# A change to a kernel

A Trainium2 kernel in raw Bass. Each change is traced through the code before it is run; then its result is given, and at the end why.

## The inputs

From the reference program:

~~~python
D_MODEL = 1024
BATCH = 1
SEQ = 512
DEPTH = 1
MIX_WIDTH = D_MODEL
ATTN_WIDTH = D_MODEL // 2
HGRN_WIDTH = MIX_WIDTH - ATTN_WIDTH
DIFF_HEADS = 4
DIFF_VDIM = ATTN_WIDTH // DIFF_HEADS
DIFF_QK = DIFF_VDIM // 2
Q_BLOCK = 128
HGRN_HEADS = 4
HGRN_DIM = HGRN_WIDTH // HGRN_HEADS
HGRN_CHUNK = 64
PEER_HEADS = 8
N_KEYS = 128
N_EXPERTS = N_KEYS * N_KEYS
PEER_TOPK = 16
PEER_QDIM = 256
PEER_QHALF = PEER_QDIM // 2
PEER_TOKEN_BLOCK = 128
N_MOD = 6
EPS = 1e-6
SPLIT_SIZES = [DIFF_HEADS * 2 * DIFF_QK, DIFF_HEADS * 2 * DIFF_QK, ATTN_WIDTH,
               HGRN_WIDTH, HGRN_WIDTH, HGRN_WIDTH, HGRN_WIDTH]
IN_COLS = sum(SPLIT_SIZES)
SPLIT_POINTS = [int(v) for v in np.cumsum(SPLIT_SIZES)[:-1]]
kernel_name = "hybrid_diffattn_hgrn2_peer_block"
_drawn_inputs = setup_inputs
def setup_inputs(seed: int = 0) -> dict:
    key = jax.random.key(seed)
    ks = jax.random.split(key, 20)
    f32 = jnp.float32
    D = D_MODEL
    nrm = lambda k, shp, s: jax.random.normal(k, shp, f32) * s
    gain = lambda k, shp: 1.0 + 0.02 * jax.random.normal(k, shp, f32)
    return {
        "x": nrm(ks[0], (BATCH, SEQ, D), 1.0),
        "c": nrm(ks[1], (BATCH, D), 1.0),
        "w_ada": nrm(ks[2], (DEPTH, D, N_MOD * D), 0.5 * D ** -0.5),
        "b_ada": nrm(ks[3], (DEPTH, N_MOD * D), 0.02),
        "g_pre_mix": gain(ks[4], (DEPTH, D)),
        "g_post_mix": gain(ks[5], (DEPTH, D)),
        "g_pre_ffn": gain(ks[6], (DEPTH, D)),
        "g_post_ffn": gain(ks[7], (DEPTH, D)),
        "w_in": nrm(ks[8], (DEPTH, D, IN_COLS), D ** -0.5),
        "lam_qk": nrm(ks[9], (DEPTH, 4, DIFF_QK), 0.1),
        "g_diff_sub": gain(ks[10], (DEPTH, DIFF_VDIM)),
        "lb_theta": nrm(ks[11], (DEPTH + 1, HGRN_WIDTH), 0.1),
        "g_hgrn_out": gain(ks[12], (DEPTH, HGRN_DIM)),
        "w_out": nrm(ks[13], (DEPTH, MIX_WIDTH, D), MIX_WIDTH ** -0.5),
        "w_pq": nrm(ks[14], (DEPTH, D, PEER_HEADS * PEER_QDIM), D ** -0.5),
        "sub_keys": nrm(ks[15], (DEPTH, PEER_HEADS, 2, N_KEYS, PEER_QHALF), PEER_QHALF ** -0.5),
        "expert_u": nrm(ks[16], (DEPTH, N_EXPERTS, D), D ** -0.5),
        "expert_v": nrm(ks[17], (DEPTH, N_EXPERTS, D), D ** -0.5),
    }
def setup_inputs(seed=0):
    import zlib
    import numpy as np
    out = dict(_drawn_inputs(seed))
    spreads = {}
    factors = {'g_post_ffn': 8.0, 'lam_qk': 3.484, 'lb_theta': 4.566, 'g_hgrn_out': 3.08}
    for name, (base, spread) in spreads.items():
        noise = np.random.default_rng([zlib.crc32(name.encode()), seed]).standard_normal(out[name].shape)
        drawn = base * np.exp(spread * noise) if base else spread * noise
        out[name] = __import__('jax').numpy.asarray(drawn.astype(out[name].dtype))
    for name, factor in factors.items():
        out[name] = (out[name] * factor).astype(out[name].dtype)
    return out
~~~

## The kernel

This version passes the check below. Parts that the changes do not touch are left out, as marked.

~~~python
from contextlib import ExitStack
import concourse.bass as bass
from concourse import mybir
F32 = mybir.dt.float32
F32R = mybir.dt.float32r
BF16 = mybir.dt.bfloat16
U32 = mybir.dt.uint32
ALU = mybir.AluOpType
ACT = mybir.ActivationFunctionType
AX_X = mybir.AxisListType.X
P = 128
D = 1024
S = 512
TT = S // P
KC = D // P
HEADS = 4
HD = 128
QK = 64
W4 = HEADS * S
# ... lines 20 to 23 left out
LAM_INIT = 0.2
# ... lines 25 to 27 left out
RAW = 4
# ... lines 29 to 33 left out
DT = TT - 1
# ... lines 35 to 38 left out
SLOTS = PH * TOPK
# ... lines 40 to 45 left out
        self.sem = sem
        self.n = 0
    def then(self, eng, ins):
        self.n += 1
        ins.then_inc(self.sem, 1)
        eng.wait_ge(self.sem, self.n)
class LoopSteps:
    def __init__(self, sem, i, each):
        self.sem, self.i, self.each = sem, i, each
        self.n = 0
    def then(self, eng, ins):
        self.n += 1
        ins.then_inc(self.sem, 1)
        eng.wait_ge(self.sem, self.i * self.each + self.n)
# ... lines 60 to 63 left out
def build(nc, a):
    with ExitStack() as outer:
        m = Memory()
        def sb(name, shape, dt=F32, stack=outer):
            return stack.enter_context(nc.sbuf_tensor(name, shape, dt))
        def sem(name):
            return outer.enter_context(nc.semaphore(name))
        m.sb, m.sem = sb, sem
        m.psum = [outer.enter_context(nc.psum_tensor(f"bank{i}", [P, 512], F32)) for i in range(8)]
# ... lines 73 to 75 left out
        m.ident = sb("ident", [P, P])
        m.ident_bf = sb("ident_bf", [P, P], BF16)
        m.ones = sb("ones", [P, P])
        m.eps = sb("eps", [P, 1])
# ... lines 80 to 84 left out
        m.scale = sb("norm_scale", [P, KC])
        m.rowg = sb("rowg", [P, 2, D])
        m.ss = sb("sumsq", [P, TT])
        m.rstd = sb("rstd", [P, TT])
        m.rows = sb("rows", [P, TT, D])
        m.gsub = sb("sub_gains", [P, 2])
        m.unit_landed = [sem(f"unit_landed{i}") for i in range(RAW)]
        m.unit_hi = sem("unit_hi")
        m.unit_lo = sem("unit_lo")
        m.unit_used = sem("unit_used")
# ... lines 95 to 109 left out
        at = 3 * (DT + TT) * SLOTS
# ... lines 111 to 113 left out
        m.raw = m.sb("raw3", [P, RAW, UNIT])
        m.hl = m.sb("hl3", [P, 2, SPLIT[1], UNIT], F32R)
# ... lines 116 to 127 left out
def units_load(nc, sp, m, src, raw, n0, count, after=None, done=0):
# ... lines 129 to 143 left out
def units_hi(nc, act, m, raw, hl, n0, count, done=0):
    def body(i, k, first):
        for u in range(done if first else 0, RAW):
            act.wait_ge(m.unit_landed[u], k * 16 + (n0 // RAW + 1) * 16)
            if not (first and n0 == 0 and u < m.split):
                act.wait_ge(m.unit_used, i + (n0 - m.split + 1 + u))
            nc.scalar.activation(hl[:, 0, u % m.split, :], raw[:, u, :], ACT.Copy).then_inc(m.unit_hi, 1)
    body(0, 0, True)
    if count > RAW:
        with act.Fori(1, count // RAW) as k:
            body(k * RAW, k, False)
# ... lines 155 to 159 left out
def column_units_pe(nc, pe, m, hl, n0, e0, count, piece_lo=None):
# ... lines 161 to 184 left out
def row_units_pe(nc, pe, m, hl, n0, e0, groups, banks_free=True):
# ... lines 186 to 202 left out
def row_units_dve(nc, dve, m, raw, hl, dst, n0, e0, groups, after=None, done=0, evac=None,
                  between=None):
    if not done:
        unit_lo(nc, dve, m, raw, hl, 0, n0)
    for g in range(groups):
        for u in range(RAW):
            if not (g == groups - 1 and u == RAW - 1) and not (g == 0 and u + 1 < done):
                unit_lo(nc, dve, m, raw, hl, (u + 1) % RAW, g * RAW + (n0 + u + 1))
            if between:
                between(n0 + g * RAW + u)
        dve.wait_ge(m.unit_used, g * RAW + (n0 + RAW))
        for t in range(TT):
            at = g * TT * S + t * S
            if evac:
                evac(g, t, m.psum[4 + t][:]).then_inc(m.unit_evac, 1)
            else:
                nc.vector.tensor_copy(dst[:, at:at + S], m.psum[4 + t][:]).then_inc(m.unit_evac, 1)
        if after:
            after(g)
# ... lines 222 to 225 left out
PAIRS_FIRST = (2, 4, 6)
PAIRS_LATER = tuple(range(8, 24, 2))
PAIR_HALF = (0, 1, 0, 1, 0, 1, 0, 0)
# ... lines 229 to 260 left out
def transpose_pe(nc, pe, m, xn, banks, xn_ready, bank_free, transposed, between=None, after=None):
# ... lines 262 to 274 left out
def split_act(nc, act, m, actT, banks, piece, transposed, bank_free, piece_lo, hi_ready, modulated, sh, between=None,
              turned=None):
# ... lines 277 to 290 left out
    return nc.scalar.activation(out, x, ACT.Identity, scale=m.scale[:, dc:dc + 1], bias=m.mod[:, sh + dc:sh + dc + 1])
def split_dve(nc, dve, actT, piece, hi_ready, piece_lo, between=None):
    for dc in range(KC):
# ... lines 294 to 296 left out
        nc.vector.tensor_tensor(actT[:, 1, dc, :], piece[:, dc % 2, :], actT[:, 0, dc, :].bitcast(F32),
                                ALU.subtract).then_inc(piece_lo, 1)
def stage_project(nc, a, m):
    m.keep = ExitStack()
    m.projT = m.sb("projT", [P, 4 * W4], F32, m.keep)
    m.projN = m.sb("projN", [P, 3 * TT * S], F32, m.keep)
    m.wada = m.sb("wada", [P, ADA_SLOTS, ADA, KC, P], F32, m.keep)
    m.acc = m.sb("ada_sums", [P, 32, P], F32, m.keep)
    m.small = m.sb("small2", [P, 2 * 2 * QK + 2 * HEADS + 2 * HD], F32, m.keep)
    m.lb = m.sb("lb", [P, 2, HEADS], F32, m.keep)
    m.masks = m.sb("masks", [P, len(LEVELS), P], F32, m.keep)
# ... lines 308 to 317 stand in the diff
        xn = m.projN[:, 0:TT * D].rearrange("p (t d) -> p t d", t=TT)
# ... lines 319 to 325 stand in the diff
        half = [m.wada[:, 2 * h:2 * h + 2].rearrange("p s a k n -> p (s a k n)") for h in range(2)]
        spare = m.projT[:, KC * S:]
        x_landed = [m.sem(f"x_tile{t}_landed") for t in range(TT)]
        small, c_landed, inverse_ready = m.sem("small_landed"), m.sem("c_landed"), m.sem("inverse_ready")
# ... lines 330 to 339 left out
        even_ready, odd_ready = m.sem("even_modulated1"), m.sem("odd_modulated1")
# ... lines 341 to 346 stand in the diff
            sp.dma_start(m.cact[:], a.c).then_inc(c_landed, 16)
            def chunk(c):
                slot = c % 2
                sp.dma_start(m.wada[:, slot], a.w_ada[c]).then_inc(m.ada_landed[slot], 16)
# ... lines 351 to 372 left out
            at = 4 * QK + 2 * HEADS
# ... lines 374 to 380 left out
            for n in range(RAW, 28):
                unit(n)
                for q, before in enumerate(PAIR_BEFORE):
                    if before is not None and n == PAIR_UNIT[before] + RAW + 1:
                        sp.wait_ge(m.ada_dved, len(PAIRS_FIRST) + before + 1)
                        pair(PAIRS_LATER[q], half[PAIR_HALF[q]], m.ada_landed[2 * PAIR_HALF[q]])
        @block.gpsimd
        def _(pool):
# ... lines 389 to 392 left out
            nc.gpsimd.tensor_copy(m.ident_bf[:], m.ident[:]).then_inc(ident_ready, 1)
            nc.gpsimd.memset(m.ones[:], 1.0).then_inc(const_ready, 1)
# ... lines 395 to 402 stand in the diff
            m.pool.then(pool, g.memset(m.masks[:], 0.0))
            own_mask = m.masks[:, 0, :].rearrange("p (n c) -> p n c", c=OWN)
# ... lines 405 to 418 left out
        def _(act):
# ... lines 420 to 429 left out
            for u in range(2):
                act.wait_ge(m.unit_landed[u], 16)
                nc.scalar.activation(hl[:, 0, u, :], raw[:, u, :], ACT.Copy).then_inc(m.unit_hi, 1)
            act.wait_ge(bank_free, KC)
            act.wait_ge(scale_ready, 1)
            for dc in range(KC):
# ... lines 436 to 438 left out
                else:
# ... lines 440 to 455 stand in the diff
        @block.vector
        def _(dve):
# ... lines 458 to 461 left out
            nc.vector.reciprocal(m.rstd[:], m.rstd[:]).then_inc(inverse_ready, 1)
# ... lines 463 to 485 left out
            def ada_pair(n):
                if n in PAIR_UNIT:
                    q = PAIR_UNIT.index(n)
                    if PAIR_HALF[q] == 0:
                        dve.wait_ge(m.ada_landed[0], 16 * (2 + PAIR_HALF[:q].count(0) + 1))
                    else:
                        dve.wait_ge(m.ada_landed[2], 16 * (1 + PAIR_HALF[:q].count(1) + 1))
                    ada_dve(nc, dve, m, acc, half[PAIR_HALF[q]], q)
            column_units_dve(nc, dve, m, raw, hl, m.projT, 0, 16, ada_pair)
            dve.wait_ge(small_landed, 48)
# ... lines 496 to 517 stand in the diff
        @block.tensor
# ... lines 519 to 545 left out
LEVELS = ("own", 8, 16, 32, 64)
OWN = 8
OWN_REF = 3
CHUNK = P
# ... lines 550 to 564 stand in the diff
            return m.sb(name, shape, dt, own)
        cat = m.rows
        q = m.projT[:, 2 * W4:3 * W4]
        f = m.projT[:, 3 * W4:4 * W4]
        av = m.projN[:, 0:TT * S].rearrange("p (t n) -> p t n", t=TT)
        hg = m.projN[:, TT * S:2 * TT * S]
        hi = m.projN[:, 2 * TT * S:].rearrange("p (t n) -> p t n", t=TT)
# ... lines 572 to 578 stand in the diff
        prob = sb("prob", [P, 2, 2, S])
        mixed = sb("mixed", [P, 2, S])
# ... lines 581 to 588 stand in the diff
        ss = sb("ss2", [P, 2, TT, HEADS])
        squared = sb("squared", [P, HD])
# ... lines 591 to 598 stand in the diff
        mixed_ready = m.sem("mixed_ready")
        mixed_tr = m.sem("mixed_tr")
# ... lines 601 to 609 stand in the diff
        kbT_ready = m.sem("kbT_ready")
        kv_done = m.sem("kv_done")
        state_ready = m.sem("state_ready")
# ... lines 613 to 620 stand in the diff
        last_b = b_k[:, :, CHUNK - 1:CHUNK]
        @block.gpsimd
        def _(pool):
            nc.gpsimd.memset(attnT[:], 0.0).then_inc(attn_cleared, 1)
# ... lines 625 to 632 stand in the diff
                    act.wait_ge(bias_ready, n + 1)
                    if n >= 2:
                        act.wait_ge(mixed_ready, n - 1)
                    for j in range(2):
                        A(prob[:, n % 2, j, 0:k], m.psum[2 * (n % 2) + j][:, 0:k], ACT.Exp,
                          bias=nbias[:, n % 2, j:j + 1], scale=QK ** -0.5, accum_out=Z[:, n % 2, j:j + 1]
                          ).then_inc(probs_ready, 1)
# ... lines 640 to 645 stand in the diff
                    act.wait_ge(mixed_tr, n - 1)
                    if n >= 4:
                        act.wait_ge(attn_out, n - 3)
                    A(mixedT[:, n % 2, 0:k], m.psum[4][:, 0:k], ACT.Copy).then_inc(mixedT_ready, 1)
                if n >= 3:
                    act.wait_ge(attn_read, n - 2)
# ... lines 652 to 662 stand in the diff
                    A(E[:, 1, :], E[:, 1, :], ACT.Exp).then_inc(exp_ready, 1)
# ... lines 664 to 710 stand in the diff
                    dve.wait_ge(level_done, u + 1)
                    V.copy_predicated(attnT[:, h, :].rearrange("p (n c) -> p n c", c=P),
                                      masks[:, level, :].bitcast(U32).unsqueeze(1).to_broadcast([P, NCH, P]),
# ... lines 714 to 735 stand in the diff
                    V.tensor_tensor(out[:, :, h:], e[:, :, h:], qv[:, :, h:], ALU.mult).then_inc(f_ready, 1)
            def carry(i):
                dve.wait_ge(kv_done, i + 1)
                st = state[:, i, :].rearrange("p (h v) -> p h v", h=HEADS)
                kv = m.psum[7 - i % 2][:].rearrange("p (h v) -> p h v", h=HEADS)
                if i == 0:
                    V.tensor_copy(st, kv).then_inc(state_ready, 1)
                else:
                    dve.wait_ge(state_ready, i)
                    before = state[:, i - 1, :].rearrange("p (h v) -> p h v", h=HEADS)
# ... lines 746 to 751 stand in the diff
                    dve.wait_ge(scores, n + 1)
# ... lines 753 to 757 left out
                if 1 <= n <= STEPS_A:
# ... lines 759 to 767 left out
                    V.scalar_tensor_tensor(mixed[:, o % 2, 0:k], prob[:, o % 2, 1, 0:k], rz[:, o % 2, 1:2],
                                           mixed[:, o % 2, 0:k], ALU.mult, ALU.add).then_inc(mixed_ready, 1)
                if n in KV_AT:
                    carry(KV_AT[n])
                if n in PRODUCTS:
# ... lines 773 to 831 stand in the diff
            aq, ak = m.projT[:, 0:W4], m.projT[:, W4:2 * W4]
            def level_matmuls(n):
                for u in range(2 * (n - LEVEL_AT), 2 * (n - LEVEL_AT) + 2):
                    level, h = divmod(u, HEADS)
                    pe.wait_ge(f_ready, 2 * level + 2)
                    if u >= 2:
# ... lines 838 to 845 stand in the diff
                    pe.wait_ge(f_ready, 2 * len(LEVELS) + 2)
                    pe.wait_ge(level_copied, HEADS * len(LEVELS))
                if i >= 2:
# ... lines 849 to 855 stand in the diff
                if i >= 2:
                    pe.wait_ge(state_ready, i - 1)
                for h in range(HEADS):
                    last = T.matmul(m.psum[7 - i % 2][:, h * HD:(h + 1) * HD], kbT[:, i, h * HD:(h + 1) * HD],
# ... lines 860 to 874 stand in the diff
                    h, t = divmod(n, TT)
                    k = (t + 1) * P
                    if n >= 2:
                        pe.wait_ge(probs_ready, 2 * (n - 1))
# ... lines 879 to 897 left out
                for i in KB_AT.get(n, ()):
# ... lines 899 to 908 stand in the diff
                    if o >= 1:
                        pe.wait_ge(mixedT_ready, o)
                    for kb in range(o % TT + 1):
# ... lines 912 to 918 stand in the diff
    with ExitStack() as own:
        catT = m.sb("catT", [P, 2, KC, S], F32R, own)
        raw, hl = m.raw, m.hl
# ... lines 922 to 928 left out
        sem = m.sem
# ... lines 930 to 941 left out
        root = m.sb("root", [P, TT], F32, own)
# ... lines 943 to 966 left out
        def _(act):
            A = nc.scalar.activation
            rounds = n0 // RAW
            def hi(n):
                act.wait_ge(m.unit_landed[n % RAW], (rounds + n // RAW + 1) * 16)
                if n >= RAW:
                    act.wait_ge(m.unit_used, n0 + n - RAW + 1)
                A(hl[:, 0, n % RAW, :], raw[:, n % RAW, :], ACT.Copy).then_inc(m.unit_hi, 1)
# ... lines 975 to 1078 left out
        def _(pe):
            T = nc.tensor
# ... lines 1081 to 1147 left out
def candidate_sums(eng, out, first, second):
    at = 0
# ... lines 1150 to 1152 left out
        last = eng.tensor_tensor(o, first[:, :, a0:a1].unsqueeze(3).to_broadcast([P, TT, c, n]),
                                 second[:, :, 0:n].unsqueeze(2).to_broadcast([P, TT, c, n]), ALU.add)
        at += c * n
    return last
def stage_select(nc, a, m):
    with ExitStack() as own:
        def sb(name, shape, dt=F32):
            return m.sb(name, shape, dt, own)
        qT = sb("qT", [P, RAW, S])
        keys = sb("keys", [P, HJ * NKEY])
        raw, hl = m.raw, m.hl
# ... lines 1164 to 1185 left out
        sem = m.sem
# ... lines 1187 to 1245 left out
        def _(act):
            def hi(i, k, u):
                act.wait_ge(m.unit_landed[u], k * 16 + (n0 // RAW + 1) * 16)
                act.wait_ge(m.unit_used, i + (n0 - m.split + 1 + u))
                nc.scalar.activation(hl[:, 0, u % m.split, :], raw[:, u, :], ACT.Copy).then_inc(m.unit_hi, 1)
# ... lines 1251 to 1414 left out
ROUND = 8
ACT_ROWS = 4
PER = 4
# ... lines 1418 to 1421 left out
def stage_gates(nc, a, m):
    with ExitStack() as own:
        def sb(name, shape, dt=F32):
            return m.sb(name, shape, dt, own)
        slotsT, raw, hl = m.slotsT, m.raw, m.hl
# ... lines 1427 to 1433 left out
        sem = m.sem
# ... lines 1435 to 1483 left out
        def _(act):
            A = nc.scalar.activation
            def hi(n):
                act.wait_ge(m.unit_landed[n % RAW], (n0 // RAW + n // RAW + 1) * 16)
                act.wait_ge(m.unit_used, n0 - m.split + 1 + n)
                A(hl[:, 0, n % m.split, :], raw[:, n % RAW, :], ACT.Copy).then_inc(m.unit_hi, 1)
# ... lines 1490 to 1494 left out
            def scale_rows(r):
                act.wait_ge(hits_ready, r + 1)
                if r >= BUFS:
                    act.wait_ge(gated, (r + 1 - BUFS) * CHUNKS)
                for u in range(pool_n, ROUND):
                    at = r * ROUND + u
                    last = A(onehot1[:, r % BUFS, u, :], hits[:, r % BUFS, :, u], ACT.Copy,
                             scale=slotsT[:, 2, at:at + 1])
                last.then_inc(act_rows, 1)
# ... lines 1504 to 1592 left out
        raw, hl, kept, gates = m.raw, m.hl, m.kept, m.gates_in
        sem = m.sem
# ... lines 1595 to 1647 left out
            def hi(n):
                act.wait_ge(m.unit_landed[n % RAW], (n0 // RAW + n // RAW + 1) * 16)
                act.wait_ge(m.unit_used, n0 - m.split + 1 + n)
                A(hl[:, 0, n % m.split, :], raw[:, n % RAW, :], ACT.Copy).then_inc(m.unit_hi, 1)
# ... lines 1652 to 1749 left out
SEQUENCE = group_order()
# ... lines 1751 to 1753 left out
        def sb(name, shape, dt=F32):
            return m.sb(name, shape, dt, own)
# ... lines 1756 to 1764 left out
        sem = m.sem
# ... lines 1766 to 1775 left out
        squares, roots, out_ready = sem("squares5"), sem("roots5"), sem("out_ready")
# ... lines 1777 to 1986 left out
    def get(name):
        return np.asarray(inputs[name])
# ... lines 1989 to 1998 left out
    theta = get("lb_theta")
# ... lines 2000 to 2008 left out
        "small": np.concatenate([np.tile(get("lam_qk")[0].reshape(1, -1), (P, 1)), by_partition(theta[0]),
                                 by_partition(theta[1]), np.tile(get("g_diff_sub"), (P, 1)),
                                 np.tile(get("g_hgrn_out"), (P, 1))], axis=1),
# ... lines 2012 to 2029 left out
~~~

## The check

Each version is built for the chip and then run in the instruction-level simulator with its race detector on. The run must end, and the outputs must be finite and agree with the reference within bounds. A version can fail by a data race, a semaphore race, a deadlock, NaN or inf, wrong values, a read of memory that it has not written, or a refusal by the build. The simulator fills memory that was never written with NaN and refuses most reads of bytes that still belong to an earlier tile.

## Change 1, to the kernel above

~~~diff
--- before.py
+++ after.py
@@ -308,10 +308,23 @@
     m.negmask = m.sb("negmask", [P, P], BF16, m.keep)
     m.ada_landed = [m.sem(f"ada_landed{i}") for i in range(ADA_SLOTS)]
     m.ada_used, m.ada_dved = m.sem("ada_used"), m.sem("ada_dved")
+    m.levels = [m.sb("level_pairs", [P, W4], F32, m.keep)[:], m.rowg[:].rearrange("p a d -> p (a d)")]
+    m.lamp = m.sb("lamp", [P, 2 * QK], F32, m.keep)
+    m.lams = m.sb("lams", [P, 4], F32, m.keep)
+    m.diff_ready, m.exp_ready, m.f_ready = m.sem("diff_ready"), m.sem("exp_ready"), m.sem("f_ready")
+    m.lam_ready = m.sem("lam_ready")
     m.kk = m.wada[:, 2].rearrange("p a k n -> p (a k n)")
     q = m.projT[:, 2 * W4:3 * W4]
     f = m.projT[:, 3 * W4:4 * W4]
     theta = m.small[:, 4 * QK:4 * QK + 2 * HEADS]
+    lam = m.small[:, 0:4 * QK]
+    lamp, lams = m.lamp, m.lams
+    kk = m.kk
+    own_pair = [m.rows[:, 2 * i:2 * i + 2, :].rearrange("p t d -> p (t d)") for i in range(2)]
+    expo = m.wada[:, 3].rearrange("p a k n -> p (a k n)")
+    diff_ready, exp_ready, f_ready = m.diff_ready, m.exp_ready, m.f_ready
+    def blocks(x, c):
+        return x.rearrange("p (n c) -> p n c", c=c)
     with ExitStack() as own:
         x = m.rows
         m.actT = m.sb("actT1", [P, 2, KC, S], F32R, own)
@@ -319,7 +332,7 @@
         raw = m.sb("raw1", [P, RAW, UNIT], F32, own)
         hl = m.sb("hl1", [P, 2, SPLIT[0], UNIT], F32R, own)
         m.split = SPLIT[0]
-        restart = m.sb("restart", [P, W4], BF16, own)
+        restart = m.projN[:, 2 * TT * S:2 * TT * S + W4 // 2].bitcast(BF16)
         acc = m.acc
         scratch = acc[:, 32 - KC:].rearrange("p a n -> p (a n)")
         xT = m.projT[:, 0:KC * S].rearrange("p (k s) -> p k s", k=KC)
@@ -341,6 +354,7 @@
         small_landed, theta_diff, sig_ready = m.sem("small_landed2"), m.sem("theta_diff"), m.sem("sig_ready")
         gate_ready, log_ready, restart_ready = m.sem("gate_ready"), m.sem("log_ready"), m.sem("restart_ready")
         first_summed, mod_summed = m.sem("first_summed"), m.sem("mod_summed")
+        lam_sums, lam_exps = m.sem("lam_sums"), m.sem("lam_exps")
         block = own.enter_context(nc.Block())
         @block.sync
         def _(sp):
@@ -395,8 +409,8 @@
             nc.gpsimd.memset(m.eps[:], EPS).then_inc(const_ready, 1)
             nc.gpsimd.memset(m.zero[:], 0.0).then_inc(const_ready, 1)
             g = nc.gpsimd
-            m.pool.then(pool, g.memset(restart[:], 1.0))
-            g.memset(restart[:].rearrange("p (n c) -> p n c", c=CHUNK)[:, :, 0:1], 0.0).then_inc(restart_ready, 1)
+            m.pool.then(pool, g.memset(restart, 1.0))
+            g.memset(restart.rearrange("p (n c) -> p n c", c=CHUNK)[:, :, 0:1], 0.0).then_inc(restart_ready, 1)
             m.pool.then(pool, g.memset(m.negmask[:], 0.0))
             g.affine_select(out=m.negmask[:], in_=m.negmask[:], compare_op=ALU.is_ge, fill=NEG, base=0,
                             pattern=[[-1, P]], channel_multiplier=1)
@@ -440,16 +454,40 @@
                     act.wait_ge(odd_ready, dc // 2 + 1)
                 nc.scalar.activation(m.actT[:, 0, dc, :], xT[:, dc, :], ACT.Copy).then_inc(hi_ready, 1)
             units_hi(nc, act, m, raw, hl, 0, 16, 2)
-            units_hi(nc, act, m, raw, hl, 16, RAW)
+            A = nc.scalar.activation
+            def hi(n):
+                act.wait_ge(m.unit_landed[n % RAW], 16 * (n // RAW + 1))
+                act.wait_ge(m.unit_used, n - 1)
+                A(hl[:, 0, n % 2, :], raw[:, n % RAW, :], ACT.Copy).then_inc(m.unit_hi, 1)
+            def exponentials(level):
+                h = LEVELS[level]
+                act.wait_ge(diff_ready, level + 1)
+                e = blocks(expo, 2 * h)
+                m.act.then(act, A(e[:, :, 0:h], e[:, :, 0:h], ACT.Exp, scale=-1.0))
+                A(e[:, :, h:], e[:, :, h:], ACT.Exp).then_inc(exp_ready, 1)
+            hi(16)
+            hi(17)
             act.wait_ge(theta_diff, 1)
-            nc.scalar.activation(m.lb[:, 0, :], theta[:, 0:HEADS], ACT.Sigmoid).then_inc(sig_ready, 1)
+            A(m.lb[:, 0, :], theta[:, 0:HEADS], ACT.Sigmoid).then_inc(sig_ready, 1)
             act.wait_ge(m.unit_evac, 16)
-            nc.scalar.activation(f, f, ACT.Sigmoid).then_inc(sig_ready, 1)
-            nc.scalar.activation(q, q, ACT.Silu).then_inc(sig_ready, 1)
-            units_hi(nc, act, m, raw, hl, 16 + RAW, RAW)
+            A(f, f, ACT.Sigmoid).then_inc(sig_ready, 1)
+            A(q, q, ACT.Silu).then_inc(sig_ready, 1)
+            hi(18)
             act.wait_ge(gate_ready, 1)
-            nc.scalar.activation(f, f, ACT.Ln).then_inc(log_ready, 1)
-            units_hi(nc, act, m, raw, hl, 16 + 2 * RAW, RAW)
+            A(f, f, ACT.Ln).then_inc(log_ready, 1)
+            hi(19)
+            hi(20)
+            act.wait_ge(lam_sums, 1)
+            A(lams[:, 2:4], lams[:, 0:2], ACT.Exp).then_inc(lam_exps, 1)
+            act.wait_ge(diff_ready, 1)
+            m.act.then(act, A(own_pair[1], expo, ACT.Exp))
+            A(own_pair[0], expo, ACT.Exp, scale=-1.0).then_inc(exp_ready, 1)
+            hi(21)
+            exponentials(1)
+            hi(22)
+            exponentials(2)
+            for n in range(23, 28):
+                hi(n)
             hg = m.projN[:, TT * S:2 * TT * S]
             act.wait_ge(m.unit_evac, 16 + 2 * TT)
             nc.scalar.activation(hg, hg, ACT.Silu)
@@ -496,22 +534,68 @@
             nc.vector.tensor_scalar(m.gsub[:, 0:1], m.gsub[:, 0:1], 1.0 - LAM_INIT, None, ALU.mult)
             nc.vector.tensor_tensor(theta[:, 0:HEADS], theta[:, 0:HEADS], theta[:, HEADS:2 * HEADS],
                                     ALU.subtract).then_inc(theta_diff, 1)
-            def gates_of_recurrence(g):
-                V = nc.vector
-                if g == 0:
-                    dve.wait_ge(sig_ready, 2)
-                    m.dve.then(dve, V.tensor_scalar(m.lb[:, 1, :], m.lb[:, 0, :], -1.0, 1.0, ALU.mult, ALU.add))
-                    for h in range(HEADS):
-                        fh = f[:, h * S:(h + 1) * S]
-                        last = V.tensor_scalar(fh, fh, m.lb[:, 1, h:h + 1], m.lb[:, 0, h:h + 1], ALU.mult, ALU.add)
-                    m.dve.then(dve, last)
-                    dve.wait_ge(m.ada_dved, len(PAIRS_FIRST) + PAIR_HALF.index(1, 5) + 1)
-                    V.tensor_scalar(m.kk, f, -1.0, 1.0, ALU.mult, ALU.add).then_inc(gate_ready, 1)
-                elif g == 1:
-                    dve.wait_ge(log_ready, 1)
-                    dve.wait_ge(restart_ready, 1)
-                    m.dve.then(dve, V.tensor_tensor_scan(f, restart[:], f, 0.0, ALU.mult, ALU.add))
-            row_units_dve(nc, dve, m, raw, hl, m.projN, 16, 16, 3, gates_of_recurrence, between=ada_pair)
+            V = nc.vector
+            def lambda_products():
+                lv = lam.rearrange("p (a b) -> p a b", b=2 * QK)
+                m.dve.then(dve, V.tensor_tensor(lamp[:].rearrange("p (a b) -> p a b", b=QK), lv[:, :, 0:QK],
+                                                lv[:, :, QK:2 * QK], ALU.mult))
+                V.tensor_reduce(lams[:, 0:2], lamp[:].rearrange("p (a b) -> p a b", b=QK), AX_X, ALU.add
+                                ).then_inc(lam_sums, 1)
+            def gates_of_recurrence():
+                dve.wait_ge(sig_ready, 2)
+                m.dve.then(dve, V.tensor_scalar(m.lb[:, 1, :], m.lb[:, 0, :], -1.0, 1.0, ALU.mult, ALU.add))
+                for h in range(HEADS):
+                    fh = f[:, h * S:(h + 1) * S]
+                    last = V.tensor_scalar(fh, fh, m.lb[:, 1, h:h + 1], m.lb[:, 0, h:h + 1], ALU.mult, ALU.add)
+                m.dve.then(dve, last)
+                dve.wait_ge(m.ada_dved, len(PAIRS_FIRST) + PAIR_HALF.index(1, 5) + 1)
+                V.tensor_scalar(m.kk, f, -1.0, 1.0, ALU.mult, ALU.add).then_inc(gate_ready, 1)
+            def sums_of_logs():
+                dve.wait_ge(log_ready, 1)
+                dve.wait_ge(restart_ready, 1)
+                m.dve.then(dve, V.tensor_tensor_scan(f, restart, f, 0.0, ALU.mult, ALU.add))
+            def difference(level):
+                h = LEVELS[level] if level else OWN // 2
+                at = h - 1 if level else OWN_REF
+                if level == 1:
+                    dve.wait_ge(exp_ready, 1)
+                elif level:
+                    dve.wait_ge(f_ready, 2 * level)
+                bv = blocks(f, 2 * h)
+                V.tensor_tensor(blocks(expo, 2 * h), bv, bv[:, :, at:at + 1].to_broadcast([P, W4 // (2 * h), 2 * h]),
+                                ALU.subtract).then_inc(diff_ready, 1)
+            def products(level):
+                dve.wait_ge(exp_ready, level + 1)
+                if level == 0:
+                    dve.wait_ge(sig_ready, 3)
+                    V.tensor_tensor(own_pair[0], own_pair[0], kk, ALU.mult).then_inc(f_ready, 1)
+                    V.tensor_tensor(own_pair[1], own_pair[1], q, ALU.mult).then_inc(f_ready, 1)
+                    return
+                h = LEVELS[level]
+                out, e = blocks(m.levels[level - 1], 2 * h), blocks(expo, 2 * h)
+                kv, qv = blocks(kk, 2 * h), blocks(q, 2 * h)
+                V.tensor_tensor(out[:, :, 0:h], e[:, :, 0:h], kv[:, :, 0:h], ALU.mult).then_inc(f_ready, 1)
+                V.tensor_tensor(out[:, :, h:], e[:, :, h:], qv[:, :, h:], ALU.mult).then_inc(f_ready, 1)
+            def between_units(n):
+                ada_pair(n)
+                if n == 17:
+                    lambda_products()
+                    gates_of_recurrence()
+                elif n == 19:
+                    sums_of_logs()
+                    difference(0)
+                elif n == 20:
+                    dve.wait_ge(lam_exps, 1)
+                    m.dve.then(dve, V.tensor_tensor(lams[:, 0:1], lams[:, 3:4], lams[:, 2:3], ALU.subtract))
+                    V.tensor_scalar(lams[:, 0:1], lams[:, 0:1], -LAM_INIT, None, ALU.add).then_inc(m.lam_ready, 1)
+                    products(0)
+                    difference(1)
+                elif n == 21:
+                    products(1)
+                    difference(2)
+                elif n == 23:
+                    products(2)
+            row_units_dve(nc, dve, m, raw, hl, m.projN, 16, 16, 3, between=between_units)
             dve.wait_ge(m.ada_dved, len(PAIRS_FIRST) + len(PAIRS_LATER))
             dve.wait_ge(mod_summed, 1)
             nc.vector.tensor_tensor(m.mod[:, 16:48], m.psum[3][:, 0:32], m.bada[:, 16:48], ALU.add)
@@ -550,15 +634,15 @@
 NCH = S // CHUNK
 STEPS_A = HEADS * TT
 LAST = 3
-LEVEL_AT = 4
+EARLY_LEVELS = 3
+LEVEL_AT = 0
 LEVEL_END = LEVEL_AT + HEADS * len(LEVELS) // 2
-ITEMS = {1: 0, 3: 1, 5: 2, 7: 3, 9: 4, 11: "kb"}
-PRODUCTS = {2: 0, 4: 1, 6: 2, 8: 3, 10: 4, 12: "kb"}
-KB_AT = {14: (0, 1), 15: (2,)}
-KV_AT = {15: 0, 16: 1, 17: 2}
-OUT_AT = {17: (0,), 18: (1, 2)}
-SLOT_E = (0, 0, 1, 0, 1)
-SLOT_F = ((0, 1), (2, 2), (3, 3), (0, 0), (1, 1))
+ITEMS = {0: 3, 2: 4, 4: "kb"}
+PRODUCTS = {1: 3, 3: 4, 6: "kb"}
+KB_AT = {10: (0, 1), 11: (2,)}
+KV_AT = {12: 0, 13: 1, 14: 2}
+OUT_AT = {15: 0, 16: 1, 17: 2, 18: 3}
+FINISH_AT = {16: 0, 17: 1, 18: 2}
 def stage_mix(nc, a, m):
     with ExitStack() as own:
         def sb(name, shape, dt=F32):
@@ -572,7 +656,7 @@
         kk = m.kk
         b = f
         E = m.wada[:, 0:2].rearrange("p s a k n -> p s (a k n)")
-        F = sb("F", [P, 4, W4])
+        F = sb("F", [P, 2, W4])
         attnT = sb("attnT", [P, HEADS, S])
         kbT = sb("kbT", [P, NCH - 1, HEADS * HD])
         state = sb("state", [P, NCH - 1, HEADS * HD])
@@ -581,8 +665,7 @@
         mixedT = sb("mixedT", [P, 2, S])
         masks, negmask = m.masks, m.negmask
         decay = sb("decay", [P, HEADS * NCH])
-        lamp = sb("lamp", [P, 2 * QK])
-        lams = sb("lams", [P, 4])
+        lams = m.lams
         nbias = sb("nbias", [P, 2, 2])
         Z = sb("Z", [P, 2, 2])
         rz = sb("rz", [P, 2, 2])
@@ -591,8 +674,7 @@
         small = m.small
         lam = small[:, 0:4 * QK]
         attn_cleared = m.sem("attn_cleared")
-        lam_sums = m.sem("lam_sums")
-        lam_exps = m.sem("lam_exps")
+        multiplied = m.sem("multiplied")
         scores = m.sem("scores")
         bias_ready = m.sem("bias_ready")
         probs_ready = m.sem("probs_ready")
@@ -601,9 +683,7 @@
         mixedT_ready = m.sem("mixedT_ready")
         attn_out = m.sem("attn_out")
         attn_read = m.sem("attn_read")
-        diff_ready = m.sem("diff_ready")
-        exp_ready = m.sem("exp_ready")
-        f_ready = m.sem("f_ready")
+        diff_ready, exp_ready, f_ready = m.diff_ready, m.exp_ready, m.f_ready
         level_done = m.sem("level_done")
         level_copied = m.sem("level_copied")
         kb_tr = m.sem("kb_tr")
@@ -613,8 +693,10 @@
         hgrn_out = m.sem("hgrn_out")
         squares = m.sem("squares")
         sums = m.sem("sums")
-        attn_root, attn_inverse = m.sem("attn_root"), m.sem("attn_inverse")
-        roots, inverses, scaled = m.sem("roots"), m.sem("inverse_norms"), m.sem("scaled_rows")
+        roots, inverses = m.sem("roots"), m.sem("inverse_norms")
+        own_keys, own_queries = [cat[:, 2 * i:2 * i + 2, :].rearrange("p t d -> p (t d)") for i in range(2)]
+        pairs = [(own_keys, own_queries)] + [(x, x) for x in (m.levels[0], m.levels[1], F[:, 0, :], F[:, 1, :])]
+        chunk_keys, chunk_queries = m.levels[0], m.levels[1]
         hgv = hg.rearrange("p (t n) -> p t n", t=TT)
         block = own.enter_context(nc.Block())
         b_k = b.rearrange("p (n c) -> p n c", c=CHUNK)
@@ -625,8 +707,12 @@
         @block.scalar
         def _(act):
             A = nc.scalar.activation
-            act.wait_ge(lam_sums, 1)
-            A(lams[:, 2:4], lams[:, 0:2], ACT.Exp).then_inc(lam_exps, 1)
+            def square_of_out(t):
+                act.wait_ge(hgrn_out, t + 1)
+                A(E[:, 0, t * S:(t + 1) * S], m.psum[6 + t % 2][:], ACT.Square).then_inc(squares, 1)
+            def root(t):
+                act.wait_ge(sums, t + 1)
+                A(ss[:, :, t, :], ss[:, :, t, :], ACT.Sqrt, bias=m.eps[:, 0:1], scale=1.0 / HD).then_inc(roots, 1)
             for n in range(STEPS_A + LAST):
                 if n < STEPS_A:
                     k = (n % TT + 1) * P
@@ -640,6 +726,8 @@
                 if n >= 3:
                     h, t = divmod(n - 3, TT)
                     act.wait_ge(attn_out, n - 2)
+                    if n == 3:
+                        act.wait_ge(level_done, HEADS)
                     A(cat[:, t, h * HD:(h + 1) * HD], m.psum[5][:, 0:HD], ACT.Copy).then_inc(attn_read, 1)
                 if 2 <= n < STEPS_A + 2:
                     k = ((n - 2) % TT + 1) * P
@@ -652,11 +740,7 @@
                     m.act.then(act, A(squared[:], cat[:, t, h * HD:(h + 1) * HD], ACT.Square,
                                       accum_out=ss[:, 0, t, h:h + 1]))
                 item = ITEMS.get(n)
-                if item == 0:
-                    act.wait_ge(diff_ready, 1)
-                    m.act.then(act, A(E[:, 1, :], E[:, 0, :], ACT.Exp))
-                    A(E[:, 0, :], E[:, 0, :], ACT.Exp, scale=-1.0).then_inc(exp_ready, 1)
-                elif item == "kb":
+                if item == "kb":
                     act.wait_ge(diff_ready, len(LEVELS) + 1)
                     m.act.then(act, A(decay[:].rearrange("p (n o) -> p n o", o=1), last_b, ACT.Exp))
                     m.act.then(act, A(E[:, 0, :], b, ACT.Exp))
@@ -664,47 +748,20 @@
                 elif item is not None:
                     h = LEVELS[item]
                     act.wait_ge(diff_ready, item + 1)
-                    e = E[:, SLOT_E[item], :].rearrange("p (n c) -> p n c", c=2 * h)
+                    e = E[:, item - EARLY_LEVELS, :].rearrange("p (n c) -> p n c", c=2 * h)
                     m.act.then(act, A(e[:, :, 0:h], e[:, :, 0:h], ACT.Exp, scale=-1.0))
                     A(e[:, :, h:], e[:, :, h:], ACT.Exp).then_inc(exp_ready, 1)
                 for i in KB_AT.get(n, ()):
                     act.wait_ge(kb_tr, i + 1)
                     A(kbT[:, i, :], m.psum[6 + i % 2][:], ACT.Copy).then_inc(kbT_ready, 1)
-            def square_of_out(t):
-                act.wait_ge(hgrn_out, t + 1)
-                A(E[:, 0, t * S:(t + 1) * S], m.psum[t][:], ACT.Square).then_inc(squares, 1)
-            def root(t):
-                act.wait_ge(sums, t + 1)
-                A(ss[:, 1, t, :], ss[:, 1, t, :], ACT.Sqrt, bias=m.eps[:, 0:1], scale=1.0 / HD).then_inc(roots, 1)
-            def scale_out(t):
-                act.wait_ge(inverses, t + 1)
-                for h in range(HEADS):
-                    last = A(cat[:, t, (HEADS + h) * HD:(HEADS + h + 1) * HD], m.psum[t][:, h * HD:(h + 1) * HD],
-                             ACT.Copy, scale=ss[:, 1, t, h:h + 1])
-                last.then_inc(scaled, 1)
-            A(ss[:, 0], ss[:, 0], ACT.Sqrt, bias=m.eps[:, 0:1], scale=1.0 / HD).then_inc(attn_root, 1)
-            for t in range(TT - 1):
-                square_of_out(t)
-            root(0)
-            root(1)
-            scale_out(0)
-            root(2)
-            scale_out(1)
-            square_of_out(TT - 1)
-            scale_out(2)
+                if n in OUT_AT:
+                    square_of_out(OUT_AT[n])
+                if n in FINISH_AT:
+                    root(FINISH_AT[n])
             root(TT - 1)
-            scale_out(TT - 1)
         @block.vector
         def _(dve):
             V = nc.vector
-            lv = lam.rearrange("p (a b) -> p a b", b=2 * QK)
-            m.dve.then(dve, V.tensor_tensor(lamp[:].rearrange("p (a b) -> p a b", b=QK), lv[:, :, 0:QK],
-                                            lv[:, :, QK:2 * QK], ALU.mult))
-            V.tensor_reduce(lams[:, 0:2], lamp[:].rearrange("p (a b) -> p a b", b=QK), AX_X, ALU.add
-                            ).then_inc(lam_sums, 1)
-            dve.wait_ge(lam_exps, 1)
-            m.dve.then(dve, V.tensor_tensor(lams[:, 0:1], lams[:, 3:4], lams[:, 2:3], ALU.subtract))
-            m.dve.then(dve, V.tensor_scalar(lams[:, 0:1], lams[:, 0:1], -LAM_INIT, None, ALU.add))
             def level_copies(n):
                 for u in range(2 * (n - LEVEL_AT), 2 * (n - LEVEL_AT) + 2):
                     level, h = divmod(u, HEADS)
@@ -714,22 +771,16 @@
                                       m.psum[6 + u % 2][:].rearrange("p (n c) -> p n c", c=P)
                                       ).then_inc(level_copied, 1)
             def products(level):
-                if level == 0:
-                    dve.wait_ge(exp_ready, 1)
-                    V.tensor_tensor(F[:, 0, :], E[:, 0, :], kk, ALU.mult).then_inc(f_ready, 1)
-                    V.tensor_tensor(F[:, 1, :], E[:, 1, :], q, ALU.mult).then_inc(f_ready, 1)
-                elif level == "kb":
+                if level == "kb":
                     dve.wait_ge(exp_ready, len(LEVELS) + 1)
                     dve.wait_ge(level_done, 3 * HEADS)
-                    V.tensor_tensor(F[:, 3, :], E[:, 1, :], kk, ALU.mult).then_inc(f_ready, 1)
-                    V.tensor_tensor(F[:, 2, :], E[:, 0, :], q, ALU.mult).then_inc(f_ready, 1)
+                    V.tensor_tensor(chunk_keys, E[:, 1, :], kk, ALU.mult).then_inc(f_ready, 1)
+                    V.tensor_tensor(chunk_queries, E[:, 0, :], q, ALU.mult).then_inc(f_ready, 1)
                 else:
                     h = LEVELS[level]
                     dve.wait_ge(exp_ready, level + 1)
-                    if level == 3:
-                        dve.wait_ge(level_done, HEADS)
-                    out = F[:, SLOT_F[level][0], :].rearrange("p (n c) -> p n c", c=2 * h)
-                    e = E[:, SLOT_E[level], :].rearrange("p (n c) -> p n c", c=2 * h)
+                    out = F[:, level - EARLY_LEVELS, :].rearrange("p (n c) -> p n c", c=2 * h)
+                    e = E[:, level - EARLY_LEVELS, :].rearrange("p (n c) -> p n c", c=2 * h)
                     kv = kk.rearrange("p (n c) -> p n c", c=2 * h)
                     qv = q.rearrange("p (n c) -> p n c", c=2 * h)
                     V.tensor_tensor(out[:, :, 0:h], e[:, :, 0:h], kv[:, :, 0:h], ALU.mult).then_inc(f_ready, 1)
@@ -746,6 +797,21 @@
                     dec = decay[:].rearrange("p (h n) -> p h n", h=HEADS)[:, :, i:i + 1].to_broadcast([P, HEADS, HD])
                     m.dve.then(dve, V.tensor_tensor(st, before, dec, ALU.mult))
                     V.tensor_tensor(st, st, kv, ALU.add).then_inc(state_ready, 1)
+            def sum_squares(t):
+                dve.wait_ge(squares, t + 1)
+                V.tensor_reduce(ss[:, 1, t, :], E[:, 0, t * S:(t + 1) * S].rearrange("p (h v) -> p h v", v=HD),
+                                AX_X, ALU.add).then_inc(sums, 1)
+            def times_gate(t):
+                dve.wait_ge(hgrn_out, t + 1)
+                V.tensor_tensor(cat[:, t, HEADS * HD:], m.psum[6 + t % 2][:], hgv[:, t, :], ALU.mult
+                                ).then_inc(multiplied, 1)
+            def scale_rows(t):
+                dve.wait_ge(roots, t + 1)
+                V.reciprocal(ss[:, :, t, :], ss[:, :, t, :]).then_inc(inverses, 1)
+                dve.wait_ge(inverses, t + 1)
+                dve.wait_ge(multiplied, t + 1)
+                rows = cat[:, t, :].rearrange("p (a h v) -> p a h v", a=2, h=HEADS)
+                V.tensor_tensor(rows, rows, ss[:, :, t, :].unsqueeze(3).to_broadcast([P, 2, HEADS, HD]), ALU.mult)
             for n in range(STEPS_A + LAST):
                 if n < STEPS_A:
                     k = (n % TT + 1) * P
@@ -773,59 +839,29 @@
                     products(PRODUCTS[n])
                 item = ITEMS.get(n)
                 if item is not None:
-                    if item == 0:
-                        bv = b.rearrange("p (n c) -> p n c", c=OWN)
-                        e = E[:, 0, :].rearrange("p (n c) -> p n c", c=OWN)
-                        ref = bv[:, :, OWN_REF:OWN_REF + 1].to_broadcast([P, W4 // OWN, OWN])
-                        V.tensor_tensor(e, bv, ref, ALU.subtract).then_inc(diff_ready, 1)
-                    elif item == "kb":
+                    if item == "kb":
                         dve.wait_ge(f_ready, 2 * len(LEVELS))
                         e = E[:, 1, :].rearrange("p (n c) -> p n c", c=CHUNK)
                         V.tensor_tensor(e, last_b.to_broadcast([P, HEADS * NCH, CHUNK]), b_k, ALU.subtract
                                         ).then_inc(diff_ready, 1)
                     else:
-                        dve.wait_ge(f_ready, 2 if item <= 2 else 2 * (item - 1))
                         h = LEVELS[item]
                         bv = b.rearrange("p (n c) -> p n c", c=2 * h)
-                        e = E[:, SLOT_E[item], :].rearrange("p (n c) -> p n c", c=2 * h)
+                        e = E[:, item - EARLY_LEVELS, :].rearrange("p (n c) -> p n c", c=2 * h)
                         ref = bv[:, :, h - 1:h].to_broadcast([P, W4 // (2 * h), 2 * h])
                         V.tensor_tensor(e, bv, ref, ALU.subtract).then_inc(diff_ready, 1)
                 if n == LEVEL_AT:
                     dve.wait_ge(attn_cleared, 1)
                 if LEVEL_AT <= n < LEVEL_END:
                     level_copies(n)
-            def sum_squares(t):
-                dve.wait_ge(squares, t + 1)
-                V.tensor_reduce(ss[:, 1, t, :], E[:, 0, t * S:(t + 1) * S].rearrange("p (h v) -> p h v", v=HD),
-                                AX_X, ALU.add).then_inc(sums, 1)
-            def inverse(t):
-                dve.wait_ge(roots, t + 1)
-                V.reciprocal(ss[:, 1, t, :], ss[:, 1, t, :]).then_inc(inverses, 1)
-            def attention_rows(t):
-                cv = cat[:, t, 0:HEADS * HD].rearrange("p (h v) -> p h v", v=HD)
-                V.tensor_tensor(cv, cv, ss[:, 0, t, :].unsqueeze(2).to_broadcast([P, HEADS, HD]), ALU.mult)
-            def recurrence_rows(t):
-                dve.wait_ge(scaled, t + 1)
-                V.tensor_tensor(cat[:, t, HEADS * HD:], cat[:, t, HEADS * HD:], hgv[:, t, :], ALU.mult)
-            dve.wait_ge(attn_root, 1)
-            V.reciprocal(ss[:, 0], ss[:, 0]).then_inc(attn_inverse, 1)
-            dve.wait_ge(attn_inverse, 1)
-            attention_rows(0)
-            sum_squares(0)
-            attention_rows(1)
-            sum_squares(1)
-            sum_squares(2)
-            inverse(0)
-            inverse(1)
-            attention_rows(2)
-            inverse(2)
-            recurrence_rows(0)
-            attention_rows(3)
-            recurrence_rows(1)
+                if n in FINISH_AT:
+                    sum_squares(FINISH_AT[n])
+                if n in OUT_AT:
+                    times_gate(OUT_AT[n])
+                if n in FINISH_AT:
+                    scale_rows(FINISH_AT[n])
             sum_squares(TT - 1)
-            recurrence_rows(2)
-            inverse(TT - 1)
-            recurrence_rows(TT - 1)
+            scale_rows(TT - 1)
         @block.tensor
         def _(pe):
             T = nc.tensor
@@ -838,8 +874,8 @@
                         pe.wait_ge(level_copied, u - 1)
                     for c in range(NCH):
                         at = slice(h * S + c * CHUNK, h * S + (c + 1) * CHUNK)
-                        last = T.matmul(m.psum[6 + u % 2][:, c * CHUNK:(c + 1) * CHUNK], F[:, SLOT_F[level][0], at],
-                                        F[:, SLOT_F[level][1], at], start=True, stop=True)
+                        last = T.matmul(m.psum[6 + u % 2][:, c * CHUNK:(c + 1) * CHUNK], pairs[level][0][:, at],
+                                        pairs[level][1][:, at], start=True, stop=True)
                     last.then_inc(level_done, 1)
             def turn_keys(i):
                 if i == 0:
@@ -849,7 +885,7 @@
                     pe.wait_ge(kbT_ready, i - 1)
                 for h in range(HEADS):
                     last = T.transpose(m.psum[6 + i % 2][:, h * HD:(h + 1) * HD],
-                                       F[:, 3, h * S + i * CHUNK:h * S + (i + 1) * CHUNK], m.ident[:])
+                                       chunk_keys[:, h * S + i * CHUNK:h * S + (i + 1) * CHUNK], m.ident[:])
                 last.then_inc(kb_tr, 1)
             def keys_values(i):
                 pe.wait_ge(kbT_ready, min(i + 2, NCH - 1))
@@ -860,15 +896,18 @@
                                     hi[:, i, h * HD:(h + 1) * HD], start=True, stop=True)
                 last.then_inc(kv_done, 1)
             def recurrence_out(t):
-                if t >= 1:
-                    pe.wait_ge(state_ready, t)
+                pe.wait_ge(state_ready, min(t + 2, NCH - 1))
+                if t >= 2:
+                    pe.wait_ge(squares, t - 1)
+                    pe.wait_ge(multiplied, t - 1)
                 for h in range(HEADS):
                     at = slice(h * S + t * CHUNK, h * S + (t + 1) * CHUNK)
-                    out = m.psum[t][:, h * HD:(h + 1) * HD]
+                    out = m.psum[6 + t % 2][:, h * HD:(h + 1) * HD]
                     last = T.matmul(out, attnT[:, h, t * CHUNK:(t + 1) * CHUNK], hi[:, t, h * HD:(h + 1) * HD],
                                     start=True, stop=(t == 0))
                     if t >= 1:
-                        last = T.matmul(out, F[:, 2, at], state[:, t - 1, h * HD:(h + 1) * HD], start=False, stop=True)
+                        last = T.matmul(out, chunk_queries[:, at], state[:, t - 1, h * HD:(h + 1) * HD],
+                                        start=False, stop=True)
                 last.then_inc(hgrn_out, 1)
             for n in range(STEPS_A + LAST):
                 if n < STEPS_A:
@@ -899,10 +938,8 @@
                     turn_keys(i)
                 if n in KV_AT:
                     keys_values(KV_AT[n])
-                for t in OUT_AT.get(n, ()):
-                    if t == 0:
-                        pe.wait_ge(probs_ready, 2 * STEPS_A)
-                    recurrence_out(t)
+                if n in OUT_AT:
+                    recurrence_out(OUT_AT[n])
                 if 2 <= n < STEPS_A + 2:
                     o = n - 2
                     pe.wait_ge(mixed_ready, o + 1)
@@ -912,7 +949,6 @@
                         last = T.transpose(m.psum[4][:, kb * P:(kb + 1) * P], mixed[:, o % 2, kb * P:(kb + 1) * P],
                                            m.ident[:])
                     last.then_inc(mixed_tr, 1)
-            recurrence_out(TT - 1)
     m.keep.close()
 def stage_join(nc, a, m):
     h2T = m.actT
~~~

### Trace

1. Hunks in order.
- `stage_project` head: new tensors `level_pairs`, `lamp`, `lams` in `m.keep`; `m.levels[1]` aliases `m.rowg`; `own_pair` aliases `m.rows`; `expo` is `wada[:, 3]`; semaphores `diff_ready`, `exp_ready`, `f_ready`, `lam_ready` move or appear.
- `restart` becomes a BF16 view of `projN` columns 4096 to 5119; its memsets follow.
- New `lam_sums`, `lam_exps`.
- Scalar block: `hi(16)` to `hi(27)` by hand, with lambda and level 0 to 2 exponentials between them.
- Vector block: gates, scan, differences and products move into `between_units` at n = 17, 19, 20, 21, 23.
- New step tables; `F` shrinks to 2 slots; `lams` is shared; `multiplied` added; `pairs`, `chunk_keys`, `chunk_queries`.
- `stage_mix` scalar: lambda block removed, `level_done` wait at n == 3, `square_of_out` and `root` inside the loop, banks 6 and 7.
- `stage_mix` vector: lambda and level 0 removed; `sum_squares`, `times_gate`, `scale_rows` added.
- Tensor: `pairs`, `chunk_keys`, `recurrence_out` into `m.psum[6 + t % 2]` inside the loop.

2. `hi(n)` against `units_hi`. With n0 = 16, u = 0 the old waits are `unit_landed` 80 and `unit_used` 17 − split. `hi(16)` waits 16·5 = 80 and 15, which agrees for split 2, as `n % 2` and the `range(2)` prelude suggest. `SPLIT[0]` is left out.

3. Order of `between(n)`. `between(n0 + g * RAW + u)` follows `unit_lo` of unit n+1. Is there a cycle? Scalar: `hi(18)` precedes the wait on `gate_ready`; vector gives it at n = 17 after lo(18), needing `hi(18)` and `sig_ready` 2, both earlier. `log_ready` precedes `hi(19)`; vector needs it at n = 19 after lo(20). Scalar then waits `diff_ready` 1, made at n = 19, and issues `hi(21)` only after it. Vector's n = 19 needs only `hi(20)`. `hi(21)` waits `unit_used` 20, needing lo(19), done. At n = 20 vector waits `exp_ready` 1, given before `hi(21)`. `exponentials(1)` waits `diff_ready` 2 from n = 20, after lo(21); `hi(22)` follows, n = 21 gives `diff_ready` 3. The chain advances every time.

4. `ada_dved` in the gates: `len(PAIRS_FIRST) + PAIR_HALF.index(1, 5) + 1` = 3 + 5 + 1 = 9, so pair q = 5 must be consumed by n = 17, where before n = 19 sufficed. `PAIR_UNIT` is left out. If met, q = 5 is the last user of half 1 (slots 2 and 3), so `kk` and `expo` are free.

5. `restart` inside `projN`. GpSimd writes columns 4096 to 5119. `xn` covers 0 to 4095, disjoint. Group g = 2 is evacuated to `g * TT * S` = 4096 onward, after n = 27. The scan runs at n = 19 under `m.dve.then`, so it completes first. 1024 fp32 words give 2048 BF16 = W4.

6. `expo` reuse. `difference(1)` waits `exp_ready` 1, carried by the second Exp; the first is closed by `m.act.then`. `difference(2)` waits `f_ready` 4, both halves of `products(1)`. Each product waits `exp_ready` level + 1. `own_pair` overwrites the x rows, long after the norm of x on the scalar chain; later readers of x are left out, and `cat = m.rows` already reused them. `m.rowg` as `levels[1]` is 2·1024 = W4; its writers are left out.

7. `stage_mix` counts at entry: `diff_ready` 3, `exp_ready` 3, `f_ready` 6. Level matmuls wait `2 * level + 2`: levels 0 to 2 pass; level 3 (n = 6, 7) needs 8, made at n = 1; level 4 (n = 8, 9) needs 10, made at n = 3. Item 3 at n = 0 gives `diff_ready` 4, item 4 gives 5, `kb` gives 6. Numbers agree.

8. `E` slots. The `kb` difference into `E[:, 1]` waits `f_ready` 10. The scalar write of `E[:, 0]` waits `diff_ready` 6, after that. `products("kb")` at n = 6 waits `level_done` 12 (u = 11, n = 5), before overwriting `levels[0]` and `levels[1]`; `level_copied` 10 was issued at n = 4. Closed.

9. `cat` against `own_keys` and `own_queries`. Level 0 is u = 0 to 3; the first attention copy at n = 3 waits `level_done` 4. Later writes follow it.

10. Banks 6 and 7 through the key path. `turn_keys(0)` waits `level_copied` 20. Keys 0, 1, 2 go to banks 6, 7, 6. `keys_values(0)` writes bank 7 after `kbT_ready` 2; (1) writes bank 6 after 3; (2) writes bank 7 after `state_ready` 1. `recurrence_out(0)` waits `state_ready` 2, freeing bank 6; t = 1 waits 3, freeing bank 7. For t = 2 the waits `squares` 1 and `multiplied` 1 free bank 6; t = 3 likewise with 2. Per head, `start=True` and its accumulating partner are adjacent, so no open group loses its bits.

11. Two readers of one bank. At n = 15 scalar runs `act.wait_ge(hgrn_out, 1)` then `A(E[...], m.psum[6][:], ACT.Square)`. At n = 15 vector runs `dve.wait_ge(hgrn_out, 1)` then `V.tensor_tensor(cat[...], m.psum[6][:], hgv, mult)`. Does anything order them? `sum_squares` at n = 15 is not run, since 15 is not in `FINISH_AT`. At n = 16 vector waits `squares` 1 only, then reads bank 7 in `times_gate(1)`, while `square_of_out(1)` reads bank 7, which would give `squares` 2. Scalar never waits on `multiplied`. The same holds for t = 2 and 3. Before the change only the scalar engine read these banks. The Trainium skill, PSUM — Partial Sum Buffer, states that ScalarE and VectorE on one bank and quadrant collide even when both read, with wrong data and an error status. All four tiles have this unordered pair, released by the same increment.

12. `root(t)` now covers `ss[:, 0, t, :]`. Head 3 of tile t is step 12 + t, squared at n = 15 + t under `m.act.then`; `root(t)` runs at n = 16 + t, and `root(3)` after the loop. `scale_rows(t)` reads attention rows ordered through `roots`, and waits `inverses` and `multiplied`. `squares` overwriting `E[:, 0]` follows `products("kb")` through `f_ready` 12 and the tensor queue.

13. Removed waits. The lambda chain ends in `lam_ready`, on which no printed line waits; the reader of `lams[:, 0:1]` lies in left-out lines of the next block. `products(2)` is covered by `f_ready` 6. The removed `probs_ready` wait guarded banks 0 to 3, which the recurrence no longer uses.

14. Space: `m.keep` grows by about 8.5 KiB per partition, `restart` returns 4 KiB, `F` returns 16 KiB. The total cannot be formed; net growth in `stage_project` is about 4.5 KiB.

15. Weighing. The semaphore counts close without deadlock on the printed lines. The fault shown by them is step 11: unordered scalar and vector reads of banks 6 and 7, on every schedule. Space in step 14 and `PAIR_UNIT` in step 4 stay open but unproven. The forecast is a PSUM bank conflict.

Verdict before the run: it fails with a data race (chance of passing: 17 in 100).

### Result

The version failed with a data race.

~~~text
PsumBankConflict: PSUM bank conflict (core 0): Activation READ(bank6) and the earlier DVE READ(bank6) both use PSUM bank 6, partitions 0-31, and nothing orders them: the earlier instruction is DVE instruction #325 and engine Activation is only synchronized with DVE instructions through #320.
Prior Instruction I-1928 : DVE TensorTensor wait:S[hgrn_out]>=1 out=[dt.float32@rows_set+512:[[4096, 128], [1, 512]]] in=[dt.float32@bank6_set:[[512, 128], [1, 512]], dt.float32@projN_set+2048:[[6144, 128], [1, 512]]] op=AluOpType.mult  update:S[multiplied]++1
Current Instruction I-1593 : ACT Activation wait:S[hgrn_out]>=1 out=[dt.float32@wada_set:[[8192, 128], [1, 512]]] in=[dt.float32@bank6_set:[[512, 128], [1, 512]], 0, 1, 0] func=ActivationFunctionType.Square  update:S[squares]++1
~~~

## Trying a fix

Step 11 found it: Activation's Square and the DVE TensorTensor both read bank6 after `hgrn_out` 1, and neither waits for the other. A repair needs one direction of order for all four tiles; `times_gate` can wait on `squares`, which the scalar engine already gives.

~~~diff
--- before.py
+++ after.py
@@ -803,4 +803,5 @@
                                 AX_X, ALU.add).then_inc(sums, 1)
             def times_gate(t):
+                dve.wait_ge(squares, t + 1)
                 dve.wait_ge(hgrn_out, t + 1)
                 V.tensor_tensor(cat[:, t, HEADS * HD:], m.psum[6 + t % 2][:], hgv[:, t, :], ALU.mult
~~~

Each DVE read of bank 6 or 7 in `times_gate` now follows the Square of the same tile, and the next tile in that bank already waits for `multiplied`. No cycle appears: `square_of_out(t)` needs only `hgrn_out`, and precedes the `root` that waits for `sums`. No counts or sizes change. The left-out writers and readers of `m.rowg`, and a wrong value hidden behind this error, remain the risk. Chance of passing: 83 in 100.

The patched version passed the check.

The patched version passed, though not run on a chip; the wait on `squares` orders the two reads for all four tiles and cures the fault. The two reads of one tile may not overlap in any case, since they use the same bank and quadrants; a wait on `multiplied` in `square_of_out` would give the opposite order. "needs only `hgrn_out`" holds for the wait inside `square_of_out` but is false as an argument against a cycle, because the queue before it counts too: at n = 15 the scalar queue first waits for `mixed_tr` 14, and `square_of_out(2)` follows `root(0)`, which needs `sums` 1. The doubt about `m.rowg` guessed at left-out lines; the check found nothing there.

## Why change 1 failed

The rule comes from the Trainium skill, PSUM — Partial Sum Buffer: two engines on one bank and quadrant at once collide, even when both read. A chip would be harmed whenever the two reads overlap, with status 1004 and mostly wrong data (not run).

Before the change the recurrence output lay in `m.psum[t]` and its other reader, `scale_out`, was also scalar. The vector engine's `recurrence_rows` read `cat` after `scaled`.

The trace in hindsight. Step 11 decided it, with the right pair, bank and tile; tiles 1 to 3 were not run to a message.

One sentence of step 11 is false for banks 6 and 7: "only the scalar engine read these banks". The vector engine already read them in `level_copies` and `carry`. What only the scalar engine read was the recurrence output in `m.psum[t]`.

Steps 2, 4, 6 and 13 rested on left-out lines: `SPLIT[0]`, `PAIR_UNIT`, the users of `m.rows` and `m.rowg`, and the reader of `lams`. The build settles the space doubt of step 14, and reaching n = 15 of `stage_mix` settles step 4. The patched version keeps all these lines and passed, so the checker accepts them. No second fault showed.

To carry over. When a change gives a PSUM bank a reader on a second engine, and the two readers touch the same quadrant, check that a semaphore, or a chain of them, orders the two readers. A wait on the producing matmul that both share orders neither against the other, and two reads collide too.
